# A change to a kernel

A Trainium2 kernel in raw Bass. Each change is traced through the code before it is run; then its result is given, and at the end why.

## The inputs

From the reference program:

~~~python
D_MODEL = 1024
BATCH = 1
SEQ = 512
DEPTH = 1
GRID_W = 64
CTX_LEN = 256
M_HEADS = 8
M_QK_DIM = 64
M_V_DIM = 128
M_QK = M_HEADS * M_QK_DIM
M_V = M_HEADS * M_V_DIM
M_CHUNK = 64
H_HEADS = 8
H_K_DIM = 128
H_V_DIM = 128
H_K = H_HEADS * H_K_DIM
H_V = H_HEADS * H_V_DIM
H_CHUNK = 16
FFN_HIDDEN = 2816
N_MOD = 9
EPS = 1e-6
PROJ_SIZES = (M_QK, M_QK, M_V, M_V, 2 * M_HEADS, 2 * M_HEADS,
              H_K, 2 * H_K, H_V, H_V, D_MODEL, D_MODEL)
ATTN_HEADS = 8
KV_HEADS = 2
HEAD_DIM = 64
Q_PER_KV = ATTN_HEADS // KV_HEADS
ATTN_WIDTH = ATTN_HEADS * HEAD_DIM
KV_WIDTH = KV_HEADS * HEAD_DIM
SSM_WIDTH = D_MODEL - ATTN_WIDTH
SSM_GROUP = 16
SSM_GROUPS = SSM_WIDTH // SSM_GROUP
SSM_STATE = 64
CMP_BLOCK = 32
CMP_STRIDE = 16
CMP_HIDDEN = 256
SEL_BLOCK = 64
SEL_TOPN = 16
WINDOW = 512
Q_BLOCK = 128
FORCE_SCORE = 1.0e4
ROPE_THETA = 10000.0
FFN_DIM = 2816
CONV_WIDTH = 3
NORM_EPS = 1e-6
IN_WIDTH = ATTN_WIDTH + 6 * KV_WIDTH + 3 * ATTN_HEADS + SSM_WIDTH
def setup_inputs(seed=0):
    out = dict(first_inputs(seed))
    for name, value in second_inputs(seed + 1).items():
        if name != "x":
            out[name + "_2"] = value
    return out
def setup_inputs(seed=0):
    import zlib
    import numpy as np
    out = dict(_drawn_inputs(seed))
    spreads = {}
    factors = {'lam_re_2': 200.0,
     'lam_im_2': 32.24,
     'log_step_2': 38.008,
     'b_re_2': 36.68,
     'b_im_2': 38.072,
     'c_re_2': 37.624,
     'c_im_2': 37.152}
    for name, (base, spread) in spreads.items():
        noise = np.random.default_rng([zlib.crc32(name.encode()), seed]).standard_normal(out[name].shape)
        drawn = base * np.exp(spread * noise) if base else spread * noise
        out[name] = jnp.asarray(drawn.astype(out[name].dtype))
    for name, factor in factors.items():
        out[name] = (out[name] * factor).astype(out[name].dtype)
    return out
~~~

## The kernel

This version passes the check below. Parts that the changes do not touch are left out, as marked.

~~~python
import math
from contextlib import ExitStack
import numpy as np
import concourse.bass as bass
from concourse import mybir
F32 = mybir.dt.float32
FR = mybir.dt.float32r
U8 = mybir.dt.uint8
ALU = mybir.AluOpType
ACT = mybir.ActivationFunctionType
AX = mybir.AxisListType
D = 1024
# ... lines 13 to 15 left out
FT = 22
# ... lines 17 to 19 left out
GR1 = (4, 4, 4, 4, 4, 2)
# ... lines 21 to 60 left out
def shape_constants():
# ... lines 62 to 73 left out
    c2 = np.zeros((128, NCST2), np.float32)
    half = 32
# ... lines 76 to 186 left out
    vec = {
        "cc": np.stack([f["c"][0].reshape(8, 128).T, f["c_ctx"].reshape(8, 128).T], 2).reshape(128, 16),
        "c2": cols(f["c_2"][0]),
        "ada_b": cols(f["ada_b"][0]), "ada2_b": cols(f["b_ada_2"][0]),
        "g_ffn1": cols(f["ffn1_norm"][0]), "g_mix": cols(f["mix_norm"][0]),
        "g_ffn2": cols(f["ffn2_norm"][0]), "g_fin": cols(f["final_norm"]),
# ... lines 193 to 212 left out
class Signal:
    def __init__(self, sem, by=1):
        self.sem, self.by, self.n, self.value = sem, by, 0, {}
    def of(self, *event):
        self.n += self.by
        if self.value.setdefault(event, self.n) != self.n:
            raise ValueError(f"{event} happens twice")
        return self.sem, self.by
    def at(self, *event):
        return self, self.value.get(event, 0)
# ... lines 223 to 227 left out
class Waits:
    def __init__(self, e, counting):
        self.e, self.counting, self.met = e, counting, {}
    def wait_ge(self, signal, value):
        if self.counting:
            return
        if value <= 0:
            raise ValueError(f"no such event of {signal.value}")
        if self.met.get(id(signal), 0) < value:
            self.met[id(signal)] = value
            self.e.wait_ge(signal.sem, value)
class Ring:
    def __init__(self, bufs):
        self.bufs, self.of = list(bufs), {}
# ... lines 242 to 248 left out
        self.of[key] = i
        return self.bufs[i]
    def give(self, key, *events):
        self.free.append((self.of[key], events))
    def __call__(self, *key):
        return self.bufs[self.of.get(key, 0)]
# ... lines 255 to 266 left out
        self.more = more
def program(nc, dr, out_dram):
    ctx = ExitStack()
    with ctx:
        build(nc, dr, out_dram, ctx)
def build(nc, dr, out_dram, ctx):
    signals, rings = [], []
    def sig(name, by=1):
        signals.append(Signal(ctx.enter_context(nc.semaphore(name)), by))
        return signals[-1]
    def ring(bufs):
        rings.append(Ring(bufs))
# ... lines 279 to 283 left out
    def al(name, n, dt=F32):
        c = nc.sbuf_tensor(f"{name}{count[0]}", [128, n], dt)
        count[0] += 1
        t = c.__enter__()
        held.append(c)
        return t[:, :]
# ... lines 290 to 316 left out
    def vec(n):
        o, c = VOFF[n]
        return VECS[:, o:o + c]
# ... lines 320 to 326 left out
    mod, mod2 = sm(144), sm(48)
# ... lines 328 to 331 left out
    h1l, h1c, h2l = [sm(8) for _ in range(3)]
# ... lines 333 to 339 left out
    def m1(i, c=0):
        return modv[:, 8 * i:8 * i + 8, c]
    def m2(i):
        return mod2[:, 8 * i:8 * i + 8]
# ... lines 344 to 346 left out
    CB = [al("cb", 1024) for _ in range(2)]
# ... lines 348 to 370 left out
    f1_hid = pair("h", max(GR1), TL + TC)
# ... lines 372 to 376 left out
    for o in (0, 1024):
        OPH.append(SPARE[:, o:o + 512])
        OPL.append(SPARE[:, o + 512:o + 1024])
        OPF.append(SPAREF[:, o + 512:o + 1024])
# ... lines 381 to 468 left out
    POW = al("pow", 4 * 32 * (CH + 1)).rearrange("p (s g m) -> p s g m", s=4, g=32)
    SB5 = [al("sb5", 512).rearrange("p (m g c) -> p m g c", m=4, g=8) for _ in range(2)]
    B1, B2_, BM, BT = [al("bb", 128).rearrange("p (g c) -> p g c", g=8) for _ in range(4)]
    T5 = al("t5", 4736)
# ... lines 473 to 478 stand in the diff
    yh5 = nc.dram_tensor("s5_y", (4, 128, 512), F32, kind="Internal").ap()
    back_to(base)
    bn = [al("t", 512) for _ in range(3)]
    x2h = rows(al("x2h", KT * TL, FR), KT)
    back_to(len(held) - 1)
    XM2 = al("xm", KT * TL)
    C2 = al("c2", NCSTA)
# ... lines 486 to 551 left out
    setup = sig("setup")
# ... lines 553 to 556 left out
    mvV = sig("mv_dve")
# ... lines 558 to 561 left out
    hidA, hidP = sig("ffn_hid_hi"), sig("ffn_hid_lo")
# ... lines 563 to 565 left out
    def weight(key):
        i = slots.of.get((key,), 0)
        return slots.bufs[i][:, 0:key[2]], landed[i].at(key)
    def load(e, w, key, *done):
        ap = slots.take(w, key)
        e.dma_start(ap[:, 0:key[2]], dr[key[0]][key[1]][:, 0:key[2]]).then_inc(*landed[slots.of[(key,)]].of(key))
        slots.give((key,), *done)
    def sp_start(e, w):
        e.dma_start(VECS, dr["vec"]).then_inc(*ld.of("vec"))
        for u in range(2):
            load(e, w, ("ada", u, 2048), (rowP, u))
        o = COFF["rmF"][0]
        e.dma_start(CSTS[:, 0:o], dr["cst"][:, 0:o]).then_inc(*ldc.of("cst"))
        e.dma_start(X, dr["x"]).then_inc(*xld.of("x"))
        for u in range(2, 4):
            load(e, w, ("ada", u, 2048), (rowP, u))
        e.dma_start(XC, dr["ctx"]).then_inc(*cld.of("ctx"))
        for u in range(4, 8):
            load(e, w, ("ada", u, 2048), (rowP, u))
        m = ("m8", 0, 896)
        ap = slots.take(w, m)
        e.dma_start(ap[:, 0:896], dr["m8"]).then_inc(*landed[slots.of[(m,)]].of(m))
# ... lines 588 to 623 left out
    def act_start(e, w):
        w.wait_ge(*ld.at("vec"))
        e.activation(cs, vec("cc"), ACT.Silu).then_inc(*smallA.of("cs"))
        e.activation(cs2, vec("c2"), ACT.Silu).then_inc(*smallA.of("cs2"))
        e.activation(s5t["st"], vec("lstep"), ACT.Exp).then_inc(*cgA.of("st"))
        w.wait_ge(*setup.at("lb_sub1"))
# ... lines 630 to 638 left out
        w.wait_ge(*setup.at("eps"))
# ... lines 640 to 662 left out
    def pe_start(e, w):
# ... lines 664 to 675 left out
        banks.give(("rowT",), (setup, "mod"))
    def amp(e, w, name, g, sc, dst):
        e.scalar_tensor_tensor(out=dst, in0=sc, scalar=1.0, in1=g, op0=ALU.add, op1=ALU.mult).then_inc(*setup.of(name))
    def half(e, w, name, v, dst):
        e.tensor_scalar(dst, v, 0.5, None, ALU.mult).then_inc(*setup.of(name))
# ... lines 681 to 727 left out
    def dve_start(e, w):
        w.wait_ge(*ld.at("vec"))
        e.memset(eps, EPS).then_inc(*setup.of("eps"))
        e.tensor_tensor(mx, lbl[:, :, 0, :], lbl[:, :, 1, :], ALU.max).then_inc(*setup.of("lb_max"))
        w.wait_ge(*setup.at("lb_max"))
        e.tensor_tensor(e0, lbl[:, :, 0, :], mx, ALU.subtract).then_inc(*setup.of("lb_sub0"))
        e.tensor_tensor(e1, lbl[:, :, 1, :], mx, ALU.subtract).then_inc(*setup.of("lb_sub1"))
        w.wait_ge(*smallA.at("e1"))
        w.wait_ge(*setup.at("lb_sub1"))
        e.tensor_tensor(mx, e0, e1, ALU.add).then_inc(*setup.of("lb_sum"))
        w.wait_ge(*setup.at("lb_sum"))
        e.reciprocal(mx, mx).then_inc(*setup.of("lb_inv"))
        w.wait_ge(*setup.at("lb_inv"))
        e.tensor_tensor(lb, e0, mx, ALU.mult).then_inc(*setup.of("lb"))
        w.wait_ge(*setup.at("lb"))
        e.tensor_scalar(olb, lb, -1.0, 1.0, ALU.mult, ALU.add).then_inc(*setup.of("olb"))
# ... lines 744 to 748 left out
        w.wait_ge(*rowP.at("T"))
        e.tensor_tensor(modv[:, 0:16, :], banks("rowT")[:, 0:32].rearrange("p (f c) -> p f c", c=2),
                        vec("ada_b")[:, 0:16].unsqueeze(2).to_broadcast([128, 16, 2]), ALU.add).then_inc(*setup.of("mod"))
        w.wait_ge(*setup.at("mod"))
# ... lines 753 to 774 stand in the diff
                                       op1=ALU.mult, accum_out=dst).then_inc(*mvV.of(n, j, c))
    def dve_mv_first(e, w):
        w.wait_ge(*mvV.at(3, 1, 1))
        e.tensor_tensor(modv[:, 16:24, :], modv[:, 16:24, :],
                        vec("ada_b")[:, 16:24].unsqueeze(2).to_broadcast([128, 8, 2]), ALU.add).then_inc(*setup.of("mod_1"))
        w.wait_ge(*setup.at("mod_1"))
# ... lines 781 to 797 stand in the diff
        w.wait_ge(*there)
        e.activation(hi[:, 0:key[2]], ap, ACT.Copy).then_inc(*hiA.of(key))
    def split_lo(e, w, key, half_):
        ap, there = weight(key)
# ... lines 802 to 809 left out
    def below(key):
        i = slots.of.get((key,), 0)
# ... lines 812 to 858 left out
    def pe_then(e, w, F):
        for x, name, src, T, sq, gain, free in F.more["then"]:
            pe_squares(e, w, name, T, KT, sq, free)
    def sp_ffn(e, w, F, ready=()):
# ... lines 863 to 873 stand in the diff
            if 2 <= i + 1 < len(F.tiles):
# ... lines 875 to 880 stand in the diff
                else:
                    logs(e)
            if kind == "out":
                F.more["half"].give((key,), (dnP, F.name, n, 2 * q + 1, len(F.xs) - 1))
                continue
            F.more["half"].give((key,), (upP, F.name, j, 1, len(F.xs) - 1))
            o = 0
            for x, (xh, xl, T) in enumerate(F.xs):
                if F.more["gate"] == "swiglu":
                    w.wait_ge(*upP.at(F.name, j, 0, x))
                    s = F.more["sil"].take(w, F.name, j, x)
                    e.activation(s[:, 0:T], banks(F.name, j, 0, x)[:, 0:T], ACT.Silu).then_inc(*siluA.of(F.name, j, x))
                    F.more["sil"].give((F.name, j, x), (hidP, F.name, j, x))
                    w.wait_ge(*gateV.at(F.name, j, x))
                else:
                    cw, cb = F.more["conv"]
                    zb, ub = F.more["bufs"]
                    for y in range(2):
                        f = FT * y + j
# ... lines 900 to 904 left out
                        e.activation(u, b, ACT.Identity, scale=cw[:, 2, f:f + 1],
                                     bias=cb[:, f:f + 1]).then_inc(*convA.of(j, y, "u"))
# ... lines 907 to 909 left out
                    e.activation(s, s, ACT.Silu).then_inc(*siluA.of(F.name, j, x))
                    ub.give((j, 1), (gateP, j))
                    ub.give((j, 0), (hidP, F.name, j, x))
# ... lines 913 to 917 left out
            if F.more.get("tables") and i:
                act_tables(e, w, j)
        if F.more.get("tables"):
# ... lines 921 to 926 left out
    def dve_ffn(e, w, F):
        for i, (kind, n, q, j, key) in enumerate(F.tiles):
            if 2 <= i + 1 < len(F.tiles):
                split_lo(e, w, F.tiles[i + 1][4], F.more["half"])
            if kind == "in":
                for x, (xh, xl, T) in enumerate(F.xs):
# ... lines 933 to 937 left out
                    else:
                        cw, cb = F.more["conv"]
                        zb, ub = F.more["bufs"]
                        for y in range(2):
                            f = FT * y + j
# ... lines 943 to 946 left out
                                                   op1=ALU.add).then_inc(*convV.of(j, y, 1))
                            w.wait_ge(*convV.at(j, y, 1))
                            e.scalar_tensor_tensor(out=u[:, 2:512], in0=z[:, 0:510], scalar=cw[:, 0, f:f + 1],
                                                   in1=u[:, 2:512], op0=ALU.mult,
# ... lines 951 to 956 stand in the diff
                        split_lo(e, w, k2_, b2_half)
                for m in (2 * q, 2 * q + 1):
                    if n == len(F.groups) - 1 and q and m < 7:
                        for k in (2 * q - 2, 2 * q - 1) if m % 2 == 0 else ():
# ... lines 961 to 963 left out
                    for x, o, T, dst, g, event in F.more["into"]:
                        w.wait_ge(*dnP.at(F.name, n, m, x))
                        if n:
                            w.wait_ge(*accV.at(F.name, n - 1, m, event))
# ... lines 968 to 973 stand in the diff
            if kind == "out":
                continue
            o = 0
            for x, (xh, xl, T) in enumerate(F.xs):
# ... lines 978 to 986 left out
                e.tensor_tensor(hl_[:, q, o:o + T], s, hh_[:, q, o:o + T].bitcast(F32),
                                ALU.subtract).then_inc(*hidP.of(F.name, j, x))
                o += T
    def pe_ffn(e, w, F):
# ... lines 991 to 996 left out
        def first_out(n, nk, wh, wl):
            bounds = [(sum(z[2] for z in F.xs[:x]), F.xs[x][2]) for x in range(len(F.xs))]
# ... lines 999 to 1001 left out
            for ks in (range(nk - 1), (nk - 1,)):
                for y in range(2):
                    c = slice(128 * y, 128 * y + 128)
                    for x in range(len(F.xs)):
                        o, T = bounds[x]
                        b = banks(F.name, n, "dn", y, x)[:, 0:T]
                        for k in ks:
                            w.wait_ge(*hidP.at(F.name, sum(F.groups[:n]) + k, x))
# ... lines 1010 to 1014 left out
        wh, wl = [rows(p, KT) for p in F.more["half"](key)]
        w.wait_ge(*loV.at(key))
        for x, (xh, xl, T) in enumerate(F.xs):
            for y in range(2):
                banks.take(w, F.name, j, y, x)
            for k in range(KT):
                for norm in F.more["norm"][x]:
                    w.wait_ge(*nlV.at(norm, k))
# ... lines 1023 to 1029 left out
        for i, (kind, n, q, j, key) in enumerate(F.tiles):
            nk = KT if kind == "in" else j
            hi, lo = F.more["half"](key)
# ... lines 1033 to 1038 left out
            for y in range(2):
                c = slice(128 * y, 128 * y + 128)
                o = 0
                for x, (xh, xl, T) in enumerate(F.xs):
# ... lines 1043 to 1049 left out
                    elif kind == "out":
                        name = (F.name, n, "dn", 2 * q + y, x)
                        b = banks.take(w, *name)[:, 0:T]
                        for k in range(nk):
                            w.wait_ge(*hidP.at(F.name, sum(F.groups[:n]) + k, x))
# ... lines 1055 to 1058 left out
            if kind == "in" and F.more.get("tables"):
                pe_tables(e, w, j)
        pe_then(e, w, F)
    F1 = Ffn("f1", "f1i", "f1o", GR1, [(None, None, HALF)] * 2, f1_hid,
# ... lines 1063 to 1066 left out
    end1 = (accV, "f1", len(GR1) - 1, 7, 1)
    LAST1 = len(GR1) - 1
    PLAIN = {"P1": (0, 0), "P2": (4, 0), "P4": (4, 128)}
    def order1(j):
        return ("P1", "P2", "P5", "P6", "P7", "P3", "P4") if j else ("P1", "P2", "P5", "P7", "P3", "P6", "P4")
    def parts1(tile):
        kind, n, q, j, key = tile
        return [("in", j, P) for P in order1(j)] if kind == "in" else [("out", n, q, c) for c in range((j + 1) // 2)]
    PARTS1 = [x for t in F1.tiles for x in parts1(t)]
# ... lines 1076 to 1089 stand in the diff
    def emptied1(w, x):
        i = PLACE1[x] - NOP
        if i >= 0:
            kind, n, q, *_ = PARTS1[i]
            if kind == "in":
                w.wait_ge(*f1P.at(n, q))
            else:
                w.wait_ge(*dnP.at("f1", n, 2 * q + 1, 1))
    def raw1(x):
# ... lines 1099 to 1104 left out
        g = GR1[j]
        c = x[3]
        return weight(("f1o", 4 * j + P, 256 * g))[0][:, 512 * c:512 * c + 512]
    def here1(w, x):
        kind, j, P, *_ = x
        w.wait_ge(*weight(("f1i", j, 2048) if kind == "in" else ("f1o", 4 * j + P, 256 * GR1[j]))[1])
    def shaped(z, x):
        return rows(z[place(x)], 4) if x[0] == "in" else z[place(x)]
    def act_high1(e, w, x):
        if x[0] == "in" and x[2] not in PLAIN:
            w.wait_ge(*f1V.at("weight sum", x))
# ... lines 1116 to 1122 left out
    def dve_sum1(e, w, j, P):
# ... lines 1124 to 1130 left out
        elif P == "P6":
            w.wait_ge(*f1V.at("weight sum", ("in", j, "P5")))
            a, b, op = raw1(("in", j, "P5")), a11, ALU.subtract
        elif P == "P3":
            w.wait_ge(*f1V.at("weight sum", ("in", j, "P6")))
# ... lines 1136 to 1138 left out
        e.tensor_tensor(raw1(x), a, b, op).then_inc(*f1V.of("weight sum", x))
    def sp_ffn1(e, w):
        def get(tile):
            load(e, w, tile[4], (f1V, "weight low", parts1(tile)[-1]))
        get(F1.tiles[0])
        get(F1.tiles[1])
        e.dma_start(CB[0], dr["crow"][:, 0:1024]).then_inc(*cbL[0].of("c"))
        e.dma_start(CB[1], dr["crow"][:, 1024:2048]).then_inc(*cbL[1].of("ctx"))
# ... lines 1147 to 1155 stand in the diff
    x_parts = [("x", xv, TL, a1l, m1(0), RSL), ("c", xcv, TC, a1c, m1(0, 1), RSC)]
    x_seq = [(part, k) for part in x_parts for k in range(KT)]
    def stage(k, h):
        P = (("P5", "P7"), ("P4", "P6"))[k // 4][h]
# ... lines 1160 to 1162 left out
    def act_norm1(e, w):
# ... lines 1164 to 1191 left out
        w.wait_ge(*f1V.at("form sum", "P5"))
        act_form(e, w, "P5", "P5")
        high("P7")
        w.wait_ge(*f1V.at("form sum", "P7"))
# ... lines 1196 to 1198 left out
        w.wait_ge(*f1V.at("form sum", "P6"))
        act_form(e, w, "P6", "P6")
        high("P4")
        w.wait_ge(*f1V.at("form sum", "P4"))
        act_form(e, w, "P4", "P4")
    def dve_norm1(e, w):
# ... lines 1205 to 1214 left out
        def diff(P, a, b):
            e.tensor_tensor(form(FXF, P), form(FXF, a), form(FXF, b), ALU.subtract).then_inc(*f1V.of("form sum", P))
# ... lines 1217 to 1245 left out
        w.wait_ge(*f1V.at("form sum", "P5"))
        w.wait_ge(*f1V.at("form low", "P3"))
        diff("P6", "P6", "P5")
        w.wait_ge(*f1V.at("form sum", "P6"))
# ... lines 1250 to 1256 left out
        w.wait_ge(*f1V.at("form sum", "P4"))
# ... lines 1258 to 1260 left out
    def act_high_hid(e, w, j, half):
        hh_, hl_ = f1_hid
        n = next(i for i in range(len(GR1)) if j < sum(GR1[:i + 1]))
        q = j - sum(GR1[:n])
        if n:
            w.wait_ge(*dnP.at("f1", n - 1, 7, 1))
        w.wait_ge(*gateV.at("f1", j, half))
        e.activation(hh_[:, q, HALF * half:HALF * half + HALF], T_V if half else T_W, ACT.Copy).then_inc(*hidA.of("f1", j, half))
    def act_ffn1(e, w):
        act_norm1(e, w)
        w.wait_ge(*cbL[0].at("c"))
        w.wait_ge(*cbL[1].at("ctx"))
        for v in CB:
            e.activation(v, v, ACT.Silu).then_inc(*cbA.of("c" if v is CB[1] else "first"))
        for i, (kind, n, q, j, key) in enumerate(F1.tiles):
# ... lines 1276 to 1279 left out
            if kind == "in":
                high(*after[0:1])
                w.wait_ge(*f1P.at(j, "P1"))
                if j >= 2:
                    w.wait_ge(*gateV.at("f1", j - 2, 0))
                e.activation(T_U[j % 2], banks("f1", j, "P1")[:, 0:HALF], ACT.Copy).then_inc(*f1A.of("copied", j, "P1"))
                high(*after[1:3])
                w.wait_ge(*f1V.at("combined", j, "C11"))
                e.activation(T_W, T_W, ACT.Silu).then_inc(*siluA.of("f1", j, 0))
                high(*after[3:5])
                w.wait_ge(*f1V.at("combined", j, "C12"))
                e.activation(T_V, T_V, ACT.Silu).then_inc(*siluA.of("f1", j, 1))
# ... lines 1292 to 1295 left out
            else:
                if n == LAST1:
                    if q:
                        act_then(e, w, F1, q - 1)
# ... lines 1300 to 1312 stand in the diff
        for i, (kind, n, q, j, key) in enumerate(F1.tiles):
            after = parts1(F1.tiles[i + 1]) if i + 1 < len(F1.tiles) else []
            sums = bool(after) and after[0][0] == "in"
            u = list(range(FIRST1[i], FIRST1[i] + UNITS1[i]))
            def units(some):
                for c in some:
# ... lines 1319 to 1325 stand in the diff
                    dve_low1(e, w, x)
            def added(P):
                if sums:
                    dve_sum1(e, w, after[0][1], P)
            def joined(P, event, out, a, op=ALU.add):
                w.wait_ge(*f1P.at(j, P))
                e.tensor_tensor(out, a, banks("f1", j, P)[:, 0:HALF], op).then_inc(*f1V.of("combined", j, event))
            if kind == "in":
# ... lines 1334 to 1338 left out
                if j:
                    w.wait_ge(*hidP.at("f1", j - 1, 0))
# ... lines 1341 to 1347 left out
                if j:
                    w.wait_ge(*hidA.at("f1", j - 1, 1))
                    w.wait_ge(*hidP.at("f1", j - 1, 1))
# ... lines 1351 to 1355 left out
                if j:
                    w.wait_ge(*gateV.at("f1", j - 1, 1))
# ... lines 1358 to 1366 left out
                w.wait_ge(*siluA.at("f1", j, 1))
                e.tensor_tensor(T_V, T_V, T_Y, ALU.mult).then_inc(*gateV.of("f1", j, 1))
# ... lines 1369 to 1372 left out
                w.wait_ge(*siluA.at("f1", j, 0))
                w.wait_ge(*f1V.at("combined", j, "C21"))
                e.tensor_tensor(T_W, T_W, t_u, ALU.mult).then_inc(*gateV.of("f1", j, 0))
# ... lines 1376 to 1388 left out
            if n == LAST1 and q == 3:
                for key in HGK[0:2]:
                    split_lo1(e, w, key, hg_hi)
            for m in (2 * q, 2 * q + 1):
                if n == LAST1 and q and m < 7:
                    for k in (2 * q - 2, 2 * q - 1) if m % 2 == 0 else ():
                        dve_then(e, w, F1, k)
                if n == LAST1 and m == 7:
                    dve_then(e, w, F1, 6)
                for x, o, T, dst, g, event in F1.more["into"]:
                    w.wait_ge(*setup.at("h1c"))
                    w.wait_ge(*dnP.at("f1", n, m, x))
                    if n:
                        w.wait_ge(*accV.at("f1", n - 1, m, event))
                    e.scalar_tensor_tensor(out=dst[:, m, :], in0=banks("f1", n, "dn", m, x)[:, o:o + T],
                                           scalar=g[:, m:m + 1], in1=dst[:, m, :], op0=ALU.mult,
                                           op1=ALU.add).then_inc(*accV.of("f1", n, m, event))
# ... lines 1406 to 1409 left out
    def pool_ffn1(e, w):
        hh_, hl_ = f1_hid
        for kind, n, q, j, key in F1.tiles:
            if kind == "in":
                for half in (1, 0):
                    c = slice(HALF * half, HALF * half + HALF)
                    w.wait_ge(*hidA.at("f1", j, half))
                    e.tensor_tensor(hl_[:, q, c], T_V if half else T_W, hh_[:, q, c].bitcast(F32),
                                    ALU.subtract).then_inc(*hidP.of("f1", j, half))
    def pe_ffn1(e, w):
        hh_, hl_ = f1_hid
        def product(j, P):
            x = ("in", j, P)
            b = banks.take(w, "f1", j, P)
# ... lines 1424 to 1431 left out
        read = {"P2": "C11", "P5": "V", "P6": "U2", "P7": "U3", "P3": "C12", "P4": "C21"}
        for i, (kind, n, q, j, key) in enumerate(F1.tiles):
            if kind == "in":
                for P in order1(j):
                    product(j, P)
                    if P == "P1":
                        banks.give(("f1", j, P), (f1A, "copied", j, P))
                    else:
                        banks.give(("f1", j, P), (f1V, "combined", j, read[P]))
# ... lines 1441 to 1443 left out
            def step(y, x, k):
# ... lines 1445 to 1447 left out
                b = banks("f1", n, "dn", 2 * q + y, x)[:, 0:HALF]
                w.wait_ge(*hidP.at("f1", sum(GR1[:n]) + k, x))
# ... lines 1450 to 1452 left out
            def done(y, x, m):
                m.then_inc(*dnP.of("f1", n, 2 * q + y, x))
                banks.give(("f1", n, "dn", 2 * q + y, x), (accV, "f1", n, 2 * q + y, F1.more["emptied"][x]))
            four = [(y, x) for y in range(2) for x in range(2)]
            if q == 0:
                for y, x in four:
                    banks.take(w, "f1", n, "dn", y, x)
# ... lines 1460 to 1464 left out
            else:
                for y, x in four:
                    banks.take(w, "f1", n, "dn", 2 * q + y, x)
# ... lines 1468 to 1485 left out
    mc_parts = [("mc", xcv, TC, amc, m1(3, 1), mn[3], c1h, c1l)]
    def act_mix(e, w):
# ... lines 1488 to 1491 left out
        for k in range(KT):
            src, dst = columns(xms, x1h, k)
            w.wait_ge(*nmV.at("mx", k))
            e.activation(dst, src, ACT.Identity, bias=m1(3)[:, k:k + 1]).then_inc(*pmA.of(k))
        act_norm3(e, w, mc_parts, yc)
    def pool_mix(e, w):
        for k in range(KT):
            w.wait_ge(*pmA.at(k))
            w.wait_ge(*pmV.at(k))
            e.tensor_tensor(xms[:, k, :], xms[:, k, :], m1(3)[:, k:k + 1].to_broadcast([128, TL]),
                            ALU.add).then_inc(*pmG.of(k))
    def dve_mix(e, w):
        w.wait_ge(*end1[0].at(*end1[1:]))
        w.wait_ge(*setup.at("h2l"))
        w.wait_ge(*statA.at("mx", "exp"))
        for k in range(KT + 1):
# ... lines 1508 to 1510 left out
            if k:
                src, hi = columns(xms, x1h, k - 1)
                w.wait_ge(*pmA.at(k - 1))
                e.scalar_tensor_tensor(out=columns(xms, x1l, k - 1)[1], in0=src, scalar=m1(3)[:, k - 1:k],
# ... lines 1515 to 1519 left out
    def hgrn_items():
        out = [("fill", 0, 0), ("split", value_key(0, 0))] + [("fill", 0, p) for p in (1, 3, 4, 6, 7, 8, 2, 5)]
        out += [("gates", 0), ("fill", 0, 9), ("split", ("whf", 1, 2048)), ("logs", 0)] + [("v", 0, i) for i in range(6)] + [("prep", 0, n) for n in range(LEAD)]
        for h in range(8):
            for i in range(14):
                n = i // 2
                out += [("state", h, j, s) for j, s in {3: [(0, 0)], 5: [(0, 1)], 6: [(1, 0)], 7: [(0, 2)], 8: [(1, 1)],
                                                        10: [(1, 2)]}.get(i, [])]
                fill = [("fill", h + 1, i)] if i < 10 and h < 7 else []
                out += fill if i < 9 else []
                if i in (10, 11, 12) and h < 6:
                    out.append(("v", h // 2 + 1, 3 * (h % 2) + i - 10))
                if i == 1 and h < 7:
                    out.append(("split", ("whqg", h + 1, 2048)))
                if i == 6 and h < 6:
                    out.append(("split", value_key(h // 2 + 1, 3 * (h % 2))))
                out += {(6, 10): [("split", ("wgate", 0, 1024))], (6, 13): [("rows", 0), ("rows", 1)],
                        (7, 0): [("rows", 2), ("rows", 3)], (7, 1): [("split", ("wmq", 0, 2048))],
                        (7, 6): [("split", ("wmq", 1, 2048))], (7, 12): [("split", ("wmv", 0, 2048))]}.get((h, i), [])
                out += [("early", n) for n in {(7, 0): [1], (7, 2): [0], (7, 4): [2], (7, 6): [3], (7, 8): [4],
                                               (7, 10): [5]}.get((h, i), [])]
                out += [("drain", n) for n in {(7, 6): [0], (7, 8): [1], (7, 10): [2], (7, 12): [3]}.get((h, i), [])]
                if i in (2, 3) and h:
                    out.append(("out", h - 1, i - 2))
                if i == 1:
                    out.append(("diag", h))
                if i % 2:
                    out.append(("prod", h, n))
                    if i == 13:
                        out.append(("sel", h, 6))
                    if n + LEAD < 7:
                        out.append(("prep", h, n + LEAD))
                    elif h < 7 and n == 6:
                        out.append(("prep", h + 1, 1))
                elif n:
                    out.append(("sel", h, n - 1))
                if i == 9 and h < 7:
                    out += [("gates", h + 1)] + fill + [("logs", h + 1)]
                if i == 4 and h < 6:
                    out.append(("split", ("whf", h + 2, 2048)))
                if i == 12 and h < 7:
                    out.append(("prep", h + 1, 0))
# ... lines 1562 to 1572 left out
            ("whqg", 1, "l", "gs", 0), ("whqg", 1, "l", "gs", 1)]
    def sp_hgrn(e, w):
        def get(name, i):
            key = (name, i, 2048)
            get_key(key)
# ... lines 1578 to 1584 stand in the diff
        w.wait_ge(*nmV.at("mx", KT - 1))
        e.dma_start(xsave, X).then_inc(*saveL.of("x"))
        w.wait_ge(*nlV.at("mc", KT - 1))
        e.dma_start(BR, dr["brow"][:, 1024:2048]).then_inc(*brL.of("h"))
        w.wait_ge(*pmG.at(KT - 1))
        e.dma_start(xmsave, XMS).then_inc(*rowsL.of("x"))
        for item, *a in HG:
            if item == "fill":
                h, p = a
                if p == 0 and h:
                    get("whqg", h)
                    if h < 7:
                        get_key(value_key((h + 1) // 2, 3 * ((h + 1) % 2)))
                    if h < 7:
                        get("whf", h + 1)
                if p == 5:
                    slots.give((("whf", h, 2048),), (fP, h, "b1", "c"))
                    if h == 7:
                        load(e, w, ("wgate", 0, 1024), (mlP, "gate", 0))
                if p == 9:
                    slots.give((("whqg", h, 2048),), (fP, h, "gs", "l"))
                if p == 9 and h == 7:
# ... lines 1607 to 1610 left out
                    for u in range(2):
                        load(e, w, ("wmq", u, 2048), (mlP, "q", 2 * u + 1))
                    for u in range(2):
                        load(e, w, ("wmv", u, 2048), (mlP, "v", u, 3))
# ... lines 1615 to 1991 left out
    def sp_mlstm(e, w):
        save_out(e, w, 7)
        e.dma_start(BR2, dr["brow"][:, 0:1024]).then_inc(*brL.of("m"))
        e.dma_start(BK, dr["bkrow"]).then_inc(*brL.of("k"))
# ... lines 1996 to 2336 left out
    def act_merge(e, w):
# ... lines 2338 to 2346 left out
        for T in range(4):
            if T >= 2:
                w.wait_ge(*rnV.at("sum", T - 2))
            e.activation(NBS[:, 1024 * (T % 2):1024 * (T % 2) + 1024], hn[:, T, :], ACT.Square).then_inc(*rnA.of("sq", T))
        w.wait_ge(*rnV.at("sum", 3))
# ... lines 2352 to 2399 left out
    def dve_merge(e, w):
# ... lines 2401 to 2410 left out
        for T in range(4):
            w.wait_ge(*rnA.at("sq", T))
            e.tensor_reduce(ssq[:, 8 * T:8 * T + 8],
                            NBS[:, 1024 * (T % 2):1024 * (T % 2) + 1024].rearrange("p (h c) -> p h c", h=8), AX.X,
                            ALU.add).then_inc(*rnV.of("sum", T))
# ... lines 2416 to 2447 left out
        for u, key in enumerate(WM):
# ... lines 2449 to 2453 left out
            for k in (2 * u - 2, 2 * u - 1) if u else ():
                dve_square(e, w, "n2", TL, k, sv)
            for m in (2 * u, 2 * u + 1):
                if m == 7:
                    dve_square(e, w, "n2", TL, 6, sv)
                w.wait_ge(*mgP.at("y", m))
                w.wait_ge(*backL.at("x"))
                e.scalar_tensor_tensor(out=xv[:, m, :], in0=banks("wmo", m), scalar=m1(5)[:, m:m + 1], in1=xv[:, m, :],
# ... lines 2462 to 2466 left out
    def pe_merge(e, w):
# ... lines 2468 to 2518 left out
        pe_squares(e, w, "n2", TL, KT, sv)
# ... lines 2520 to 2527 left out
    def sp_tables(e, w, j):
        if j == 0:
            w.wait_ge(*endG[0].at(*endG[1:]))
            e.dma_start(S5C, dr["cst2"][:, NCSTA:NCST2]).then_inc(*scL.of("c"))
        if j in (0, 1, 11, 16):
# ... lines 2533 to 2535 left out
            e.dma_start(SB5[jt % 2].rearrange("p m g c -> p (m g c)"), dr["ssm"][jt]).then_inc(*sbL[jt % 2].of(jt))
# ... lines 2537 to 2679 left out
                m.then_inc(*tbP.of(jt, "K", v))
                banks.give(("tk", jt, v), (tbA, jt, "K", v))
    nfV, finV = sig("last_norm"), sig("last_norm_sum")
    B2K = [("w2q", 0, 2048), ("w2q", 1, 2048), ("w2k", 0, 2048), ("w2c", 0, 2048), ("w2s", 0, 2048), ("w2s", 1, 2048),
# ... lines 2684 to 2690 stand in the diff
    end2 = (accV, "f2", len(GR2) - 1, 7, 0)
    endN = (nfV, "fin", 7)
    def act_ffn2(e, w):
        w.wait_ge(*statP.at("n2"))
        act_rsqrt(e, w, "n2", banks("n2"), TL, D, f2_tmp[4])
        act_norm3(e, w, f2_parts, f2_tmp[0:3])
        w.wait_ge(*nlV.at("n2", KT - 1))
# ... lines 2698 to 2700 left out
    def dve_ffn2(e, w):
        w.wait_ge(*endG[0].at(*endG[1:]))
        dve_norm3(e, w, f2_parts, f2_tmp[0:3])
        w.wait_ge(*nlV.at("n2", KT - 1))
# ... lines 2705 to 2708 left out
        e.tensor_tensor(f2_tmp[5], banks("b2"), f2_tmp[4], ALU.mult).then_inc(*finV.of("sum"))
        w.wait_ge(*finV.at("sum"))
# ... lines 2711 to 2714 left out
    c2L = sig("c2", 16)
# ... lines 2716 to 2722 left out
    def sp_b2(e, w):
        for key in B2K[0:3]:
            load(e, w, key, (loV, key))
        w.wait_ge(*endN[0].at(*endN[1:]))
        e.dma_start(C2, dr["cst2"][:, 0:NCSTA]).then_inc(*c2L.of("c2"))
        for key in B2K[3:6]:
            load(e, w, key, (loV, key))
        for y in range(2):
            for i in range(2):
                load(e, w, ("c1" + "kv"[y], i, 2048), (cpP, "h", y, i, 1))
        w.wait_ge(*rpV.at(5, "sum"))
        e.dma_start(SPARE[0:64, :].bitcast(F32), K2R[64:128, :].bitcast(F32)).then_inc(*kbL.of(0))
        e.dma_start(SPARE[64:128, :].bitcast(F32), K2R[0:64, :].bitcast(F32)).then_inc(*kbL.of(1))
        for key in B2K[6:]:
            load(e, w, key, (loV, key))
# ... lines 2738 to 2749 left out
    def act_proj(e, w):
# ... lines 2751 to 2755 left out
        for r, name in enumerate(ROPE):
# ... lines 2757 to 2759 left out
            if r >= 2:
                w.wait_ge(*rpV.at(r - 2, "sum"))
# ... lines 2762 to 2773 left out
        w.wait_ge(*rpV.at(6, "sum"))
# ... lines 2775 to 2795 left out
    def dve_proj(e, w):
        w.wait_ge(*c2L.at("c2"))
        for r, (what, i) in enumerate(ROPE):
# ... lines 2799 to 2803 left out
            if what == "c":
# ... lines 2805 to 2808 left out
                for n, (dst, E, o) in enumerate(dsts):
                    e.tensor_tensor(dst, x1[E, o:512], x2_[E, o:512],
                                    ALU.add).then_inc(*rpV.of(r, "sum" if n + 1 == len(dsts) else n))
            else:
                e.tensor_tensor(x1, x1, x2_, ALU.add).then_inc(*rpV.of(r, "add"))
                for h in range(2):
                    E, hi, lo = stacked(r, h)
                    w.wait_ge(*hqA.at(r, h))
                    e.tensor_tensor(lo, x1[E, :], hi.bitcast(F32), ALU.subtract).then_inc(*rpV.of(r, "sum" if h else 0))
# ... lines 2818 to 2826 left out
        w.wait_ge(*rpV.at(6, "sum"))
# ... lines 2828 to 2853 left out
    def pool_proj(e, w):
        w.wait_ge(*c2L.at("c2"))
        for r in range(len(ROPE)):
            raw, x1 = roped(r)
            w.wait_ge(*rpA.at(r))
            if r >= 2:
                w.wait_ge(*rpV.at(r - 2, "sum"))
            e.tensor_tensor(x1, raw, cst2("cos"), ALU.mult).then_inc(*rpG.of(r))
    def pe_b2(e, w):
# ... lines 2863 to 2886 left out
        def rotate(r):
            b = banks.take(w, "rot", r)
            w.wait_ge(*c2L.at("c2"))
# ... lines 2890 to 2922 left out
        def values(half):
            wh, wl = parts(B2K[6 + half], 4)
            for i in range(4):
                b = banks.take(w, "vn", i) if half == 0 else banks("vn", i)
                t = slice(128 * i, 128 * i + 128)
                for k in range(4):
                    kk = 4 * half + k
# ... lines 2930 to 2932 left out
                if half:
# ... lines 2934 to 2955 left out
    S5T = [(4, "sum"), (0, "in")]
    def b2_items():
        out = [("comp", 0, 0), ("comp", 0, 1)]
        for n in range(36):
            if n < 32:
                out.append(("scores", n))
            if n == 1:
                out.append(("comp", 0, 2))
            if 2 <= n < 34:
                out.append(("turned", n - 2))
            if n >= 4 and n % 2 == 0:
                out.append(("values", (n - 4) // 2))
# ... lines 2968 to 3041 left out
    def act_att(e, w):
# ... lines 3043 to 3045 left out
        w.wait_ge(*c2L.at("c2"))
# ... lines 3047 to 3117 left out
    def dve_att(e, w):
# ... lines 3119 to 3123 left out
        for item, n, *more in B2:
            if item == "comp":
# ... lines 3126 to 3139 left out
                elif s == 1:
                    r = RC[n % 2]
                    w.wait_ge(*cmA.at(n, "exp"))
                    e.tensor_reduce(r, scv, AX.X, ALU.add).then_inc(*cmV.of(n, "sum"))
                    w.wait_ge(*cmV.at(n, "sum"))
# ... lines 3145 to 3188 left out
            elif item == "frame":
# ... lines 3190 to 3196 left out
                tt(W5, bP, c, ALU.mult).then_inc(*s5V.of(n, "f1"))
# ... lines 3198 to 3212 left out
    def pe_att(e, w):
        w.wait_ge(*cpV.at("vc"))
        w.wait_ge(*rpV.at(6, "sum"))
# ... lines 3216 to 3387 left out
    def pe_glu(e, w):
# ... lines 3389 to 3401 left out
        def out(m_, norm):
# ... lines 3403 to 3405 left out
            for k in range(4):
                w.wait_ge(*gnL.at(norm, k))
# ... lines 3408 to 3429 left out
    F3 = Ffn("f3", "f3i", "f3o", GR2, [(*f3_x, TL)], f3_hid, gate="conv", half=f3_half, conv=(cw, vec("conv_b")),
             bufs=(ring(ZB), ring(UB)), into=[(0, 0, TL, xv, m2(5), 0)], emptied=(0,),
             norm=(("n3",),), then=[(0, "out", xv, TL, Q3, None, None)])
# ... lines 3433 to 3530 left out
def kernel(**inputs):
# ... lines 3532 to 3535 left out
    dr = {}
    for n, a in arrays.items():
        dr[n[3:]] = nc.dram_tensor(n, a.shape, mybir.dt.from_np(a.dtype), kind="ExternalInput").ap()
# ... lines 3539 to 3543 left out
~~~

## The check

Each version is built for the chip and then run in the instruction-level simulator with its race detector on. The run must end, and the outputs must be finite and agree with the reference within bounds. A version can fail by a data race, a semaphore race, a deadlock, NaN or inf, wrong values, a read of memory that it has not written, or a refusal by the build. The simulator fills memory that was never written with NaN and refuses most reads of bytes that still belong to an earlier tile. The race detector takes semaphore waits and drains, with what follows from them, as order. Queue order serves between TensorE's matmuls and transposes, except in the row-tile case below; on another engine it does not order a compute instruction's write after an earlier compute instruction's read, whatever the distance. It also counts as data races, when nothing orders them, two engines on one PSUM bank and 32-partition quadrant, reads included; two matmuls from different row tiles of one tiling mode into one bank and quadrant; and two Pool instructions in which different Q7 cores both read or both write the same 16 partitions, the cores being counted from each operand's start partition. A wait on an engine's compute instruction covers its earlier compute instructions. Most reads of SBUF or PSUM bytes last written under another tensor's name are refused, padding included.

## Change 1, to the kernel above

~~~diff
--- before.py
+++ after.py
@@ -473,6 +473,7 @@
     A1 = al("a1", 1024)
     KO = A1[0:16, :]
     NIL = al("nil", 512)
+    CB2 = al("cb", 1024)
     tab5 = nc.dram_tensor("s5_tables", (4, 128, 4736), F32, kind="Internal").ap()
     lag5 = nc.dram_tensor("s5_lags", (16, 32, 256), F32, kind="Internal").ap()
     uh5 = nc.dram_tensor("s5_u", (4, 128, 512), F32, kind="Internal").ap()
@@ -753,22 +754,22 @@
         amp(e, w, "a1l", vec("g_ffn1"), m1(1), a1l)
         amp(e, w, "a1c", vec("g_ffn1"), m1(1, 1), a1c)
     MV = [("adat", u, 2 if u < 20 else 1) for u in range(8, 36)]
+    MV_1 = len(MV)
     MV += [("adat2", u, 1) for u in range(24)]
-    MV_CTX, MV_2 = 11, 28
     cbL, cbA = [sig(f"cb{i}", 16) for i in range(2)], sig("cb_act")
     def dve_mv(e, w, n):
         if n >= len(MV):
             return
         name, u, nv = MV[n]
         ap, there = weight((name, u, 2048))
-        w.wait_ge(*cbA.at("c2" if n >= MV_2 else "c"))
+        w.wait_ge(*cbA.at("c2" if n >= MV_1 else "c"))
         w.wait_ge(*there)
         for j in range(2):
             wv = ap[:, 1024 * j:1024 * j + 1024]
             f = 2 * u + j
             for c in range(nv):
                 dst = modv[:, f, c:c + 1] if name == "adat" else mod2[:, f:f + 1]
-                v = CB[1] if name == "adat2" else CB[c]
+                v = CB2 if name == "adat2" else CB[c]
                 if c + 1 < nv and n + j:
                     w.wait_ge(*(mvV.at(n, 0, 0) if j else mvV.at(n - 1, 1, 0)))
                 e.scalar_tensor_tensor(out=JUNK if c + 1 < nv else wv, in0=wv, scalar=1.0, in1=v, op0=ALU.mult,
@@ -781,17 +782,25 @@
         half(e, w, "h1l", m1(2), h1l)
         half(e, w, "h1c", m1(2, 1), h1c)
     def dve_mv_end(e, w):
-        w.wait_ge(*mvV.at(len(MV) - 1, 1, 0))
+        w.wait_ge(*mvV.at(MV_1 - 1, 1, 0))
         e.tensor_tensor(modv[:, 24:72, 0], modv[:, 24:72, 0], vec("ada_b")[:, 24:72], ALU.add).then_inc(*setup.of("mod_l"))
         e.tensor_tensor(modv[:, 24:40, 1], modv[:, 24:40, 1], vec("ada_b")[:, 24:40], ALU.add).then_inc(*setup.of("mod_c"))
-        e.tensor_tensor(mod2, mod2, vec("ada2_b"), ALU.add).then_inc(*setup.of("mod2"))
-        w.wait_ge(*setup.at("mod2"))
+        w.wait_ge(*setup.at("mod_c"))
         amp(e, w, "aml", vec("g_mix"), m1(4), aml)
         amp(e, w, "amc", vec("g_mix"), m1(4, 1), amc)
         amp(e, w, "a2l", vec("g_ffn2"), m1(7), a2l)
+        half(e, w, "h2l", m1(8), h2l)
+    def dve_mv_second(e, w):
+        w.wait_ge(*mvV.at(len(MV) - 1, 1, 0))
+        e.tensor_tensor(mod2, mod2, vec("ada2_b"), ALU.add).then_inc(*setup.of("mod2"))
+        w.wait_ge(*setup.at("mod2"))
         amp(e, w, "b1a", vec("g_n1"), m2(1), b1a)
         amp(e, w, "b2a", vec("g_n2"), m2(4), b2a)
-        half(e, w, "h2l", m1(8), h2l)
+    def dve_second_rows(e, w, F, i):
+        for c in F.more.get("rows2", {}).get(i, ()):
+            dve_mv(e, w, c)
+            if c == len(MV) - 1:
+                dve_mv_second(e, w)
     def split_hi(e, w, key, half_):
         ap, there = weight(key)
         hi, lo = half_.take(w, key)
@@ -863,11 +872,15 @@
         keys = [t[4] for t in F.tiles]
         for key in keys[0:2]:
             load(e, w, key, (loV, key))
+        if F.more.get("rows2"):
+            e.dma_start(CB2, dr["crow"][:, 2048:3072]).then_inc(*cbL[1].of("c2"))
         for i in range(len(keys)):
             if i + 2 < len(keys):
                 load(e, w, keys[i + 2], (loV, keys[i + 2]))
             if F.more.get("tables") and F.tiles[i][0] == "in":
                 sp_tables(e, w, F.tiles[i][3])
+            for c in F.more.get("rows2", {}).get(i, ()):
+                load(e, w, (MV[c][0], MV[c][1], 2048), (mvV, c, 1, 0))
     def act_ffn(e, w, F):
         hh_, hl_ = F.hid
         for i, (kind, n, q, j, key) in enumerate(F.tiles):
@@ -875,6 +888,8 @@
                 split_hi(e, w, F.tiles[i + 1][4], F.more["half"])
             if F.more.get("tables") and i == 1:
                 act_tables(e, w, 0)
+                w.wait_ge(*cbL[1].at("c2"))
+                e.activation(CB2, CB2, ACT.Silu).then_inc(*cbA.of("c2"))
             if kind == "out" and n == len(F.groups) - 1:
                 if q:
                     act_then(e, w, F, q - 1)
@@ -951,6 +966,7 @@
                                                    op1=ALU.add).then_inc(*convV.of(j, y, 2))
                 if F.more.get("tables"):
                     dve_tables(e, w, j)
+                dve_second_rows(e, w, F, i)
             else:
                 if F.more.get("tables") and n == len(F.groups) - 1 and q == 3:
                     for k2_ in B2K[0:2]:
@@ -968,6 +984,7 @@
                         e.scalar_tensor_tensor(out=dst[:, m, :], in0=banks(F.name, n, "dn", m, x)[:, o:o + T],
                                                scalar=g[:, m:m + 1], in1=dst[:, m, :], op0=ALU.mult,
                                                op1=ALU.add).then_inc(*accV.of(F.name, n, m, event))
+                dve_second_rows(e, w, F, i)
     def pool_ffn(e, w, F):
         hh_, hl_ = F.hid
         for kind, n, q, j, key in F.tiles:
@@ -1076,14 +1093,12 @@
     PLACE1 = {x: i for i, x in enumerate(PARTS1)}
     UNITS1 = []
     for kind_, n_, q_, *_r in F1.tiles:
-        if n_ < 2:
-            UNITS1.append(1 if kind_ == "in" or q_ % 2 == 0 else 0)
-        elif n_ < LAST1:
-            UNITS1.append(2 - q_ % 2)
+        if kind_ == "in":
+            UNITS1.append(1)
         else:
-            UNITS1.append(1 if kind_ == "in" or q_ < 2 else 0)
+            UNITS1.append(1 if q_ == 1 and n_ < 4 or q_ == 3 and n_ < 2 else 0)
     FIRST1 = [sum(UNITS1[:i]) for i in range(len(UNITS1))]
-    assert sum(UNITS1) == len(MV) and max(GR1) == 4
+    assert sum(UNITS1) == MV_1 and max(GR1) == 4
     f1P, f1A, f1V = sig("f1_product"), sig("f1_act"), sig("f1_dve")
     def place(x):
         return PLACE1[x] % NOP
@@ -1147,9 +1162,6 @@
         for i in range(len(F1.tiles)):
             for c in range(FIRST1[i], FIRST1[i] + UNITS1[i]):
                 name, u, nv = MV[c]
-                if c == MV_CTX + 1:
-                    w.wait_ge(*mvV.at(MV_CTX, 1, 1))
-                    e.dma_start(CB[1], dr["crow"][:, 2048:3072]).then_inc(*cbL[1].of("c2"))
                 load(e, w, (name, u, 2048), (mvV, c, 1, nv - 1))
             if i + 2 < len(F1.tiles):
                 get(F1.tiles[i + 2])
@@ -1300,13 +1312,9 @@
                     else:
                         logs(e)
                 high(*after)
-            if i == MV_TILE:
-                w.wait_ge(*cbL[1].at("c2"))
-                e.activation(CB[1], CB[1], ACT.Silu).then_inc(*cbA.of("c2"))
         for key in HGK[0:2]:
             split_hi1(e, w, key, hg_hi)
         act_then(e, w, F1, 3)
-    MV_TILE = 1 + next(i for i in range(len(UNITS1)) if FIRST1[i] + UNITS1[i] > MV_CTX)
     def dve_ffn1(e, w):
         w.wait_ge(*setup.at("a1c"))
         dve_norm1(e, w)
@@ -1319,7 +1327,7 @@
                     dve_mv(e, w, c)
                     if c == 3:
                         dve_mv_first(e, w)
-                    if c == len(MV) - 1:
+                    if c == MV_1 - 1:
                         dve_mv_end(e, w)
             def low(*some):
                 for x in some:
@@ -1578,7 +1586,7 @@
         def get_key(key):
             ap = slots.take(w, key)
             e.dma_start(ap, dr[key[0]][key[1]]).then_inc(*landed[slots.of[(key,)]].of(key))
-        w.wait_ge(*hidP.at("f1", FT - 1, 1))
+        w.wait_ge(*hidP.at("f1", FT - 1, 0))
         e.dma_start(masks, dr["cst"][:, COFF["rmF"][0]:NCST]).then_inc(*ldc2.of("masks"))
         for key in HGK:
             get_key(key)
@@ -2684,7 +2692,7 @@
            ("w2vg", 0, 1120), ("w2vg", 1, 1120)]
     sil2 = ring(f2_tmp[0:3])
     F2 = Ffn("f2", "f2i", "f2o", GR2, [(*f2_x, TL)], f2_hid, gate="swiglu", half=f2_half, sil=sil2, into=[(0, 0, TL, xv, h2l, 0)], emptied=(0,),
-             norm=(("n2",),), tables=True,
+             norm=(("n2",),), tables=True, rows2={i: (MV_1 + i - 3,) for i in range(3, 27)},
              then=[(0, "fin", xv, TL, Q2[0], None, None),
                    (0, "b2", xv, TL, Q2[1], vec("g_fin"), (finV, "sum"))])
     f2_parts = [("n2", xv, TL, a2l, m1(6), f2_tmp[4], *f2_x)]
~~~

### Trace

1. The diff, hunk by hunk.
 - `CB2 = al("cb", 1024)`: a new 4 KiB per partition tensor after `NIL`, in the group that `back_to(base)` frees.
 - `MV_1 = len(MV)` replaces `MV_CTX, MV_2`; `dve_mv` takes `CB2` for `adat2`.
 - `dve_mv_end` ends at the first 28 units; `dve_mv_second` makes `mod2`, `b1a`, `b2a`; `h2l` moves up; `dve_second_rows` is new.
 - `sp_ffn`: DMA into `CB2`, and row loads through `slots`.
 - `act_ffn`: Silu on `CB2` at tile 1.
 - `dve_ffn`: two calls of `dve_second_rows`.
 - `UNITS1` is rewritten; the `CB[1]` reload and its Silu leave f1.
 - `sp_hgrn` waits for half 0 of `hidP` instead of half 1.
 - `F2` gains `rows2`.

2. Do the unit counts close? `range(8, 36)` gives `MV_1` = 28. In-tiles give 22. Out-tiles give one at q=1 for n=0..3 (4) and one at q=3 for n=0,1 (2). The sum is 28, so the assertion holds. The first four in-tiles carry c=0..3, and c==3 triggers `dve_mv_first`, so `h1c` precedes its use in an out tile. In group 5 the two in-tiles carry c=26 and 27, and c==27 calls `dve_mv_end`.

3. Is everything ready in `dve_mv_end`? `mvV.at(27, 1, 0)` is the last increment of unit 27, since u=35 has nv=1. The adds over columns 24:72 need u=12..35, and the context columns 24:40 need u=12..19, where nv=2. Both lie earlier on the same DVE signal. The wait on `mod_c` also covers `mod_l`, issued before it. `h2l` reads `m1(8)`, columns 64:72, covered too. `dve_mix` waits for `h2l`, which now follows `aml`, `amc` and `a2l`, so those stay covered.

4. What did `h2l` cover that it no longer does? Previously `b1a` and `b2a` preceded it; now they come in F2 at i=26. The use of `b1a` belongs to the norm named `"b2"` in `then`. With 22 hidden tiles and weight tiles of at most 2048 columns (256 per row block), at least three groups exist, so at least 34 tiles. Tile 26 precedes the last out tiles, and a wait on `accV` of the last group or on `finV` covers the earlier DVE writes. The printed `finV.at("sum")` is such a wait. The consumers themselves are left out.

5. Do the row indices match? `rows2` maps i=3 to c=28, i=14 to c=39, i=26 to c=51. `MV` has 52 entries, so c=51 is last and calls `dve_mv_second` once. Each `adat2` entry has nv=1, so j=0,1 write `mod2` columns 2u and 2u+1 and `out=wv` overwrites only its slot. The SP release event `(mvV, c, 1, 0)` is the last read and write of that slot.

6. Can the slots deadlock? SP loads run k5, row 28, k6, row 29, and so on, while DVE at tile i does `split_lo` of key i+1 and then its row. `give` is entered at load time. Taken in ring order, row i reuses the slot of row i-1 with two slots, k(i+1) with three, or row i-2 with four. All of these finish on DVE before that row is needed. `sp_tables` stands before the row load; waits printed there concern only `endG` for j=0, and others are left out. The gate and up products do not need the row, so DVE reaches it. No cycle shows.

7. Are the `cb` signals sound? `cbL[1]` takes 16 for `ctx` and 32 for `c2`. The c2 DMA is issued in F2, long after ACT's wait for `ctx` at 16: the f1 loads reuse slots released by `mvV`, which waits for `cbA.at("c")`. Increments of the two DMAs therefore cannot mix, the danger the Trainium skill describes in "DMA: Bandwidth & Descriptors". `cbA` counts 1, 2, then 3 for `c2`. ACT waits for the DMA, writes `CB2` at tile 1, and DVE waits for 3 at tile 3. Each byte is written under the name `CB2` before it is read.

8. Who owned the bytes of `CB2` before F2? `al` and `back_to` overlay phases, so an earlier tensor may lie there. In `sp_ffn` the DMA follows only `load(e, w, key, (loV, key))` for two keys, whose slot waits are unprinted in count. The DMA into `S5C` in `sp_tables` waits for `endG`; the one into `CB2`, earlier on the queue, does not. A race would need a tensor of the merge phase at those bytes, with a use that the waits SP has passed do not cover. The addresses of those tensors and the value of `base` are left out, so an overlap cannot be shown from printed lines. This place stays open.

9. Who takes the bytes afterwards? `bn`, `x2h`, `XM2` and `C2` may overlay `CB2`. The DMA into `C2` waits for `endN`, a DVE event after tile 26, which covers the last DVE read and the ACT write before it. That direction closes.

10. Does removing the f1 reload lose an order? The removed `mvV.at(MV_CTX, 1, 1)` guarded only the overwrite of `CB[1]`, which is gone. Fewer row loads also mean fewer incidental SP waits. In `sp_hgrn` the DMA into `masks` now waits for half 0 of tile 21; `pool_ffn1` runs `for half in (1, 0)`, so half 0 is the later one and its wait covers half 1. The wait is stronger, and no `hidP` depends on `masks`.

11. Are operands legal? `CB2` is fp32 SBUF, as `CB` was; Silu in place on ACT and `scalar_tensor_tensor` with `accum_out` on DVE keep the same shapes, 128 by 1024. Growth is 4 KiB in a group whose total cannot be formed.

12. Weighing: counts, row releases and signals close. The riskiest access is the DMA into `CB2`, closed toward its readers by `w.wait_ge(*cbL[1].at("c2"))`, but toward earlier tenants left open in step 8, so a data race is the main alternative. No fault is certain on the printed lines, and the forecast is a pass with that reservation.

Verdict before the run: it passes the check (chance of passing: 57 in 100).

### Result

The version passed the check.

## Why change 1 passed

A near version read memory that it had not written, or went out of bounds:

~~~text
RuntimeError: Attempt to read data for sbuf tensor small5 (id: 12) accessed memory that's uninitialized
~~~

From that version to this one:

~~~diff
--- before.py
+++ after.py
@@ -797,4 +797,9 @@
         amp(e, w, "b1a", vec("g_n1"), m2(1), b1a)
         amp(e, w, "b2a", vec("g_n2"), m2(4), b2a)
+    def dve_second_rows(e, w, F, i):
+        for c in F.more.get("rows2", {}).get(i, ()):
+            dve_mv(e, w, c)
+            if c == len(MV) - 1:
+                dve_mv_second(e, w)
     def split_hi(e, w, key, half_):
         ap, there = weight(key)
@@ -962,6 +967,5 @@
                 if F.more.get("tables"):
                     dve_tables(e, w, j)
-                for c in F.more.get("rows2", {}).get(i, ()):
-                    dve_mv(e, w, c)
+                dve_second_rows(e, w, F, i)
             else:
                 if F.more.get("tables") and n == len(F.groups) - 1 and q == 3:
@@ -981,8 +985,5 @@
                                                scalar=g[:, m:m + 1], in1=dst[:, m, :], op0=ALU.mult,
                                                op1=ALU.add).then_inc(*accV.of(F.name, n, m, event))
-                for c in F.more.get("rows2", {}).get(i, ()):
-                    dve_mv(e, w, c)
-                    if c == len(MV) - 1:
-                        dve_mv_second(e, w)
+                dve_second_rows(e, w, F, i)
     def pool_ffn(e, w, F):
         hh_, hl_ = F.hid
~~~

The place easiest to break is the last second-layer row. `rows2={i: (MV_1 + i - 3,) for i in range(3, 27)}` puts c = 28 on tile 3 and c = 51 on tile 26; 51 is `len(MV) - 1`. Only there does `dve_mv_second` add `ada2_b` to `mod2` and write `b1a` and `b2a`. `dve_second_rows` makes that test and is called in both branches of `dve_ffn`, so the finish runs whatever the kind of tile 26.

The near version tested `c == len(MV) - 1` only in the "out" branch; its "in" branch called `dve_mv` alone. `GR2` is left out, but the message implies that tile 26 is an "in" tile: all 24 rows were computed, yet `dve_mv_second` was never emitted. The refused read of `small5` is then likely `b1a` or `b2a`; the message does not name which. It came in the simulator, not as the builder's `no such event`, so no wait that was reached asked for those `setup` events by name.

The deciding rule is the check's and the message's: bytes must be written before they are read. The kernel before the change called `dve_mv_end` at the last row in `dve_ffn1`, whose `units` made the test for any tile kind.

The trace in hindsight. The forecast was right. Step 5 decided it: 52 entries, tile 26 carries c = 51, and `dve_mv_second` is called once. It did not ask whether tile 26 is "in" or "out", the point on which the near version failed; the shared helper makes the answer immaterial.

The 28 units, the 52 entries, the at least 34 tiles and the semaphore values 16 and 32 stand.

Step 4 rested on unprinted readers of `b1a` and `b2a`, step 6 on the unprinted slot count, and step 9 on the unprinted increments of `endN`. Step 8 left the earlier tenants of `CB2` open. The pass settles steps 4 and 8 for the simulator only; a chip was not run.

To carry over. When work that ends with a finishing step is spread over the tiles of a loop with two branches, find the tile index that carries the last unit and check that the branch taken there, or both, emits the finishing step before its results are read.
